# A change to a kernel

A Trainium2 kernel in raw Bass. Each change is traced through the code before it is run; then its result is given, and at the end why.

## The inputs

From the reference program:

~~~python
D_MODEL = 2048
BATCH = 1
SEQ = 256
DEPTH = 2
CHUNK = 64
Q_BLOCK = 128
EPS = 1e-6
M_HEADS = 4
M_DQK = 128
M_DV = 256
F_HEADS = 8
F_DH = 128
G_HEADS = 4
G_DK = 256
G_DV = 512
G_RANK = 16
G_TAU = 16.0
D_FF = 5632
CONV_W = 3
N_EVEN = (DEPTH + 1) // 2
N_ODD = DEPTH // 2
EVEN_SIZES = (M_HEADS * M_DQK, M_HEADS * M_DQK, M_HEADS * M_DV, M_HEADS * M_DV, 2 * M_HEADS,
              F_HEADS * F_DH, F_HEADS * F_DH, F_HEADS * F_DH, F_HEADS)
EVEN_IN = sum(EVEN_SIZES)
EVEN_OUT = M_HEADS * M_DV + F_HEADS * F_DH
ODD_SIZES = (G_HEADS * G_DK, G_HEADS * G_DK, G_HEADS * G_DV, G_HEADS * G_DV, G_RANK)
ODD_IN = sum(ODD_SIZES)
ODD_OUT = G_HEADS * G_DV
kernel_name = "hybrid_mlstm_fox_gla_convffn_block"
_drawn_inputs = setup_inputs
def setup_inputs(seed: int = 0) -> dict:
    key = jax.random.key(seed)
    ks = jax.random.split(key, 24)
    nrm = jax.random.normal
    d = D_MODEL
    x = nrm(ks[0], (BATCH, SEQ, d), jnp.float32)
    c = nrm(ks[1], (BATCH, d), jnp.float32)
    ada_w = nrm(ks[2], (DEPTH, d, 6 * d), jnp.float32) * (0.5 * d ** -0.5)
    ada_b = 0.02 * nrm(ks[3], (DEPTH, 6 * d), jnp.float32)
    norm_w = 1.0 + 0.05 * nrm(ks[4], (DEPTH, 4, d), jnp.float32)
    even_in_w = nrm(ks[5], (N_EVEN, d, EVEN_IN), jnp.float32) * d ** -0.5
    i_b = 0.1 * nrm(ks[6], (N_EVEN, M_HEADS), jnp.float32)
    f_b = jnp.linspace(3.0, 6.0, M_HEADS)[None, :] + 0.1 * nrm(ks[7], (N_EVEN, M_HEADS), jnp.float32)
    m_gate_b = jnp.concatenate([i_b, f_b], axis=-1)
    m_norm_w = 1.0 + 0.05 * nrm(ks[8], (N_EVEN, M_HEADS * M_DV), jnp.float32)
    fox_f_b = jnp.linspace(1.0, 4.0, F_HEADS)[None, :] + 0.1 * nrm(ks[9], (N_EVEN, F_HEADS), jnp.float32)
    even_out_w = nrm(ks[10], (N_EVEN, EVEN_OUT, d), jnp.float32) * EVEN_OUT ** -0.5
    odd_in_w = nrm(ks[11], (N_ODD, d, ODD_IN), jnp.float32) * d ** -0.5
    gla_a_w2 = nrm(ks[12], (N_ODD, G_RANK, G_HEADS * G_DK), jnp.float32) * G_RANK ** -0.5
    gla_a_b = 0.1 * nrm(ks[13], (N_ODD, G_HEADS * G_DK), jnp.float32)
    gla_norm_w = 1.0 + 0.05 * nrm(ks[14], (N_ODD, G_HEADS * G_DV), jnp.float32)
    odd_out_w = nrm(ks[15], (N_ODD, ODD_OUT, d), jnp.float32) * ODD_OUT ** -0.5
    ffn_in_w = nrm(ks[16], (DEPTH, d, 2 * D_FF), jnp.float32) * d ** -0.5
    ffn_conv_w = nrm(ks[17], (DEPTH, CONV_W, 1, 2 * D_FF), jnp.float32) * CONV_W ** -0.5
    ffn_conv_b = 0.02 * nrm(ks[18], (DEPTH, 2 * D_FF), jnp.float32)
    ffn_out_w = nrm(ks[19], (DEPTH, D_FF, d), jnp.float32) * D_FF ** -0.5
    return {"x": x, "c": c, "ada_w": ada_w, "ada_b": ada_b, "norm_w": norm_w,
            "even_in_w": even_in_w, "m_gate_b": m_gate_b, "m_norm_w": m_norm_w,
            "fox_f_b": fox_f_b, "even_out_w": even_out_w, "odd_in_w": odd_in_w,
            "gla_a_w2": gla_a_w2, "gla_a_b": gla_a_b, "gla_norm_w": gla_norm_w,
            "odd_out_w": odd_out_w, "ffn_in_w": ffn_in_w, "ffn_conv_w": ffn_conv_w,
            "ffn_conv_b": ffn_conv_b, "ffn_out_w": ffn_out_w}
def setup_inputs(seed=0):
    import zlib
    import numpy as np
    out = dict(_drawn_inputs(seed))
    spreads = {}
    factors = {'m_norm_w': 4.709, 'gla_a_b': 3.974, 'gla_norm_w': 3.87, 'ffn_conv_b': 3.638}
    for name, (base, spread) in spreads.items():
        noise = np.random.default_rng([zlib.crc32(name.encode()), seed]).standard_normal(out[name].shape)
        drawn = base * np.exp(spread * noise) if base else spread * noise
        out[name] = jnp.asarray(drawn.astype(out[name].dtype))
    for name, factor in factors.items():
        out[name] = (out[name] * factor).astype(out[name].dtype)
    return out
~~~

## The kernel

This version passes the check below. Parts that the changes do not touch are left out, as marked.

~~~python
from contextlib import ExitStack
import numpy as np
import concourse.bass as bass
from concourse import mybir
F32 = mybir.dt.float32
F32R = mybir.dt.float32r
U8 = mybir.dt.uint8
ALU = mybir.AluOpType
ACT = mybir.ActivationFunctionType
AX_X = mybir.AxisListType.X
P = 128
T = 256
TB = T // P
D = 2048
DK = D // P
EPS = 1e-6
LAYERS = 2
M_HEADS, M_DQK, M_DV = 4, 128, 256
F_HEADS, F_DH = 8, 128
G_HEADS, G_DK, G_DV, G_RANK, G_TAU = 4, 256, 512, 16, 16.0
D_FF = 5632
CONV_W = 3
GATES = 16
UNIT = DK * P
RAW_SLOTS, SPLIT_SLOTS = 4, 2
# ... lines 26 to 33 stand in the diff
class Phase:
    def __init__(self, kind, layer, bodies, units, ada, group=0, dest=0, side=None, side0=0):
        self.kind, self.layer, self.bodies, self.units, self.ada = kind, layer, bodies, units, ada
        self.group, self.dest, self.side, self.side0 = group, dest, side, side0
        self.per_body = sum(ada)
        self.k_units = len(range(0, FF_GROUPS[group], 4)) if kind == "ff_down" else 4
# ... lines 40 to 46 stand in the diff
        self.end = n + self.bodies * self.units
        self.a_end = a + self.bodies * self.per_body
        self.closes = self.per_body > 0 and self.a_end % PIECES == 0
        pairs += 2 * self.bodies if self.kind == "ff_up" else 0
        return self.end, t + self.bodies * self.tiles, self.a_end, pairs
    def token_unit(self, j):
        if self.kind == "mixed" and j < 8:
            return j % 2, tail(self)[0][j // 2], j < 2, j >= 6
        tile, g = divmod(j, self.k_units)
        return tile, g, g == 0, g == self.k_units - 1
    def straight(self, i):
        first = self.a0 + i * self.per_body
        return (i < self.head or i >= self.bodies - self.peel
                or any(a % PIECES in (0, PIECES - 1) for a in range(first, first + self.per_body)))
MQ, MK, MO, FQ, FK = 0, 4, 8, 16, 24
GQ, GK, GR = 0, 8, 16
# ... lines 63 to 74 stand in the diff
              Phase("ff_down", 0, 1, 12, (1, 2, 2, 1, 2, 2, 1, 2, 2, 1, 0, 0), 2),
              Phase("gates", 1, 1, 1, (0,)),
              Phase("columns", 1, 4, 4, (2,) * 4, dest=GQ, side="decay"),
# ... lines 78 to 84 left out
    for ph in phases:
        state = ph.place(*state)
        starts_gla = ph.side == "gla" and ph.side0 == 0
        ph.head = int(starts_gla or ph.sums or ph.norms or ph.kind in ("ff_up", "ff_down"))
# ... lines 89 to 95 left out
PHASES, UNITS = plan()
X_PIECES = ((0, 0, 1024), (0, 1024, 1024), (1, 0, 1024), (1, 1024, 512), (1, 1536, 512))
S_Y, S_X = 16, 24
# ... lines 99 to 104 stand in the diff
V_GNORM = V_MNORM + M_HEADS * M_DV // P
V_AB = V_GNORM + G_HEADS * G_DV // P
V_GATEB = V_AB + G_HEADS * G_DK // P
# ... lines 108 to 110 left out
V_END = V_CONV + LAYERS * FF_TILES * (CONV_W + 1)
V_AT = 32 * T
REGION = V_AT + TB * D
OWN = {("ff_up", None): 8, ("columns", "fox"): 6, ("values", "fox"): 12, ("columns", "mlstm"): 14,
       ("values", "gla"): 8, ("columns", "gla"): 8}
class Tally:
    def __init__(self, sem, start=0):
        self.sem, self.base, self.at, self.extra = sem, start, start, 0
    def tick(self, k=1):
        self.at = self.at + k
        self.extra += k
        return k
# ... lines 123 to 126 left out
        self.base, self.per, self.extra = self.at, per, 0
        self.at = self.at + i * per
    def leave(self, trips):
        assert self.extra == self.per, (self.extra, self.per)
        self.at = self.base + trips * self.per
def repeat(eng, ph, body):
    at = 0
    while at < ph.bodies:
# ... lines 135 to 137 left out
        ph.now = at
        if stop - at > 1:
            with eng.Fori(at, stop) as i:
                body(i)
            at = stop
        else:
            body(at)
# ... lines 145 to 151 stand in the diff
            return ctx.enter_context(nc.sbuf_tensor(name, shape, dt))
        def sem(name):
            return ctx.enter_context(nc.semaphore(name))
        def flat(ap):
            return ap.rearrange("p a t -> p (a t)")
        def split2(ap, b=TB):
            return ap.rearrange("p (b c) -> p b c", b=b)
        region_at = -(-nc.sbuf_base // 32) * 32
        region = sb("region", [P, REGION])
# ... lines 161 to 164 left out
        raw = sb("raw", [P, RAW_SLOTS, UNIT])
        hi = sb("hi", [P, SPLIT_SLOTS, UNIT], F32R)
        lo = sb("lo", [P, SPLIT_SLOTS, UNIT], F32R)
        piece = sb("piece", [P, ADA_SLOTS, PIECE])
        cond = sb("cond", [P, D])
        part = sb("part", [P, 2 * PIECES])
        vec = sb("vec", [P, V_END])
        mod = sb("mod", [P, SECTIONS, DK])
        alpha = sb("alpha", [P, DK])
        gamma = sb("gamma", [P, DK])
        ident = sb("ident", [P, P])
        ones = sb("ones", [P, T])
        causal = sb("causal", [P, TB, T])
        blocks = sb("blocks", [P, LEVELS, P], U8)
        gates = sb("gates", [GATES, T])
        extra = sb("extra", [P, 4 * T])
        stat = sb("stat", [P, 72])
        yf = flat(y[:, :, :])
        yt = split2(yf)
        values = split2(region[:, V_AT:REGION])
# ... lines 185 to 193 stand in the diff
        def row(k):
            return extra[0:GATES, (1 + k) * T:(2 + k) * T]
        def fox_part(k, a, b):
# ... lines 197 to 224 left out
        bank = [ctx.enter_context(nc.psum_tensor(f"bank{k}", [P, 512], F32)) for k in range(8)]
        s_raw = [sem(f"raw_ready{j}") for j in range(RAW_SLOTS)]
        s_hi = sem("hi_ready")
# ... lines 228 to 234 stand in the diff
        s_mod = sem("section_stored")
# ... lines 236 to 244 stand in the diff
        s_yg = sem("y_scaled_by_gamma")
        s_diag = sem("diagonal_ready")
        s_tp = sem("x_transposed")
        s_na = sem("normed_by_scalar")
        s_nv = sem("normed_by_vector")
        s_hh = sem("act_hi_ready")
        s_act = sem("act_ready")
# ... lines 252 to 256 left out
        s_alpha = sem("alpha_ready")
# ... lines 258 to 278 left out
        def unit(ph, i, j):
            return ph.n0 + i * ph.units + j
        def fox_pair(ph, i, j):
            return ph.side0 + (i if ph.units == 4 else j // 4), j % 4
# ... lines 283 to 314 stand in the diff
                    for j in range(ph.units):
                        n = unit(ph, i, j)
                        if not isinstance(n, int) or n + RAW_SLOTS + 1 < UNITS:
                            sp.wait_ge(s_lo, RAW_SLOTS + n + 2)
                            load_unit(n + RAW_SLOTS + 1, (ph.n0 + j + 1) % RAW_SLOTS)
                        if ph.a0 == PAUSE and ph.kind == "mixed" and j == 3:
                            sp.wait_ge(s["gla_stored"], G_HEADS)
                            for more in range(ADA_SLOTS):
# ... lines 323 to 332 stand in the diff
                    sp.dma_start(g_w2, w2_dram).then_inc(s["loaded_a_w2"], 16)
                straight = ph.per_body > 0 and ph.a_end in (PAUSE, SECTIONS * PIECES)
                kept, ph.peel = ph.peel, max(ph.peel, int(straight))
                repeat(sp, ph, body)
                ph.peel = kept
            for k, (tb, at, size) in enumerate(X_PIECES):
                sp.wait_ge(s_x, len(X_PIECES) * (2 * LAYERS - 1) + k + 1)
                sp.dma_start(out_dram[:, tb, at:at + size], x[:, tb, at:at + size]).then_inc(s_store, 16)
            sp.wait_ge(s_store, 16 * len(X_PIECES))
        @block.scalar
        def _(sc):
            def split(n, slot, raw_slot, uses):
                sc.wait_ge(s_raw[raw_slot], 16 * uses)
                sc.wait_ge(s_unit, n + 1)
                sc.activation(hi[:, slot, :], raw[:, raw_slot, :], ACT.Copy).then_inc(s_hi, 1)
            def split_next(ph, i, j):
                m = ph.n0 + j + 1
# ... lines 350 to 356 stand in the diff
                sc.activation(at_, at_, ACT.Sqrt, bias=bias, scale=scale).then_inc(s_root, 1)
            def token_root(at, size):
                root(stat[:, at:at + size], 1.0 / D, stat[:, S_EPS:S_EPS + 1])
            def square_x(q):
                for k, (tb, at, size) in enumerate(X_PIECES):
                    if q == 0:
                        sc.wait_ge(s_in["x"], 16)
                    else:
                        sc.wait_ge(s_x, len(X_PIECES) * (q - 1) + k + 1)
                    col = S_X + 3 * tb + k - 2 * tb
                    sc.activation(yt[:, tb, at:at + size], x[:, tb, at:at + size], ACT.Square,
                                  accum_out=stat[:, col:col + 1]).then_inc(s_xsq, 1)
                    if k == 1:
                        token_root(S_RHO, 1)
                token_root(S_RHO + 1, 1)
            def pre_norm(ph):
# ... lines 373 to 390 stand in the diff
                    high(p)
                scaled(4)
# ... lines 393 to 410 left out
            def gamma_row_dmas(ph, j):
                m = 2 * ph.layer + int(ph.kind == "ff_down")
                if j == 3:
                    sc.wait_ge(s_rows, m + 1)
                    sc.dma_start(row_dram.rearrange("a (k p) -> (a k) p", p=P), gamma_rows).then_inc(s_row_out, 16)
                if j == 5:
                    if ph.kind == "mixed":
                        sc.wait_ge(*((s["mlstm_stored"], 2 + M_HEADS) if ph.layer == 0 else (s["gla_stored"], G_HEADS)))
                    sc.wait_ge(s_row_out, 16 * (m + 1))
                    sc.dma_start(gamma_row, row_dram.broadcast_to([P, D])).then_inc(s_row, 16)
            def gate_ln():
                sc.wait_ge(s_evac, 2 + 1)
                sc.activation(gate_t1, gates[:, :], ACT.Abs).then_inc(s["gate_abs_exp"], 1)
                sc.wait_ge(s["gate_abs_exp"], 1)
                sc.activation(gate_t1, gate_t1, ACT.Exp, scale=-1.0).then_inc(s["gate_abs_exp"], 1)
                sc.wait_ge(s["gate_abs_exp"], 2)
                sc.activation(gate_t1, gate_t1, ACT.Ln, bias=1.0).then_inc(s["gate_log_ready"], 1)
# ... lines 428 to 430 left out
                return stat[:, c:c + 1]
            def before_split(ph, i, j):
# ... lines 433 to 438 stand in the diff
                                          scale=float(F_DH) ** -0.5).then_inc(s["fox_queries_staged"], 1)
                if ph.side == "mlstm" and j == 0:
                    sc.wait_ge(s["fox_stored"], 2 + F_HEADS)
                    sc.wait_ge(s["mlstm_stored"], 2 * (i + 1))
                    for k in range(2):
                        sc.activation(m_q(k), u_tile(MQ + 2 * i + k), ACT.Copy,
                                      scale=float(M_DQK) ** -0.5).then_inc(s["mlstm_queries_staged"], 1)
                if ph.side == "gla" and j == 0:
                    h = ph.side0 + i
                    if first_body(h):
                        sc.wait_ge(s_mac, PAUSE)
# ... lines 450 to 456 left out
            def exps(h, lv):
# ... lines 458 to 463 left out
                sc.activation(g_e[:, 0:T].rearrange("p (n c) -> p n c", c=b), halves(g_a, b, 1), ACT.Exp,
                              scale=1.0 / G_TAU)
                sc.activation(g_e[:, T:2 * T].rearrange("p (n c) -> p n c", c=b), halves(g_r, b, 0), ACT.Exp,
                              scale=1.0 / G_TAU).then_inc(s["gla_level_decays"], 1)
# ... lines 468 to 570 left out
            def gate_work(ph, j):
# ... lines 572 to 578 left out
                    gla_squares(G_HEADS)
                if ph.layer == 1 and j == 2:
# ... lines 581 to 588 stand in the diff
                sc.activation(gelu_g[:, slot, :], conv_g[:, slot, :], ACT.Gelu_apprx_tanh).then_inc(s_gelu, 1)
            def to_mid(ph, q, slot):
                sc.wait_ge(s_mul, ph.pairs + q + 3)
                sc.activation(flat(mid[:, bass.ds(q, 1), 0:T]), ff_m[:, slot, :], ACT.Copy).then_inc(s_mh, 1)
# ... lines 593 to 604 stand in the diff
                if ph.kind == "mixed":
                    gate_tail(ph)
# ... lines 607 to 633 left out
                if ph.sums:
                    square_y(ph, CHUNKS - 1)
                    token_root(S_R, TB)
# ... lines 637 to 642 stand in the diff
                    gp.wait_ge(s_in["blocks"], 16)
                    gp.tensor_copy(blocks[:, :, :].rearrange("p l t -> p (l t)"), extra[:, :])\
                      .then_inc(s["masks_ready"], 1)
                if ph.kind == "values" and ph.layer == 0 and ph.side is None:
                    gp.wait_ge(s_evac, 2 + ph.t0 + ph.tiles)
                    gp.wait_ge(s["gate_columns_ready"], 1)
                    with gp.Fori(0, F_HEADS // 2) as i:
                        gp.wait_ge(s["fox_attended"], 2 * (i + 1))
# ... lines 651 to 653 left out
                if ph.side == "mlstm":
                    gp.wait_ge(s_evac, 2 + ph.t0)
                    gp.wait_ge(s["fox_stored"], 2 + F_HEADS)
                    with gp.Fori(0, M_HEADS // 2) as i:
                        gp.wait_ge(s["mlstm_squares_summed"], 2 * (i + 1))
# ... lines 659 to 683 left out
        def _(ve):
            own = Tally(s_v)
            roots = Tally(s_root)
            def mine():
                ve.wait_ge(s_v, own.at)
            def split(n, slot, raw_slot):
                ve.wait_ge(s_hi, n + 1)
                ve.tensor_tensor(lo[:, slot, :], raw[:, raw_slot, :], hi[:, slot, :].bitcast(F32),
                                 ALU.subtract).then_inc(s_lo, 1)
            def split_next(ph, i, j):
                m = ph.n0 + j + 1
                if isinstance(i, int) and unit(ph, i, j) + 1 >= UNITS:
                    return
                split(unit(ph, i, j) + 1, m % SPLIT_SLOTS, m % RAW_SLOTS)
            def summed(src, half, at_):
                return ve.scalar_tensor_tensor(out=src, in0=src, scalar=1.0, in1=cond[:, half * PIECE:(half + 1) * PIECE],
                                               op0=ALU.mult, op1=ALU.mult, accum_out=part[:, bass.ds(at_, 1)])
            def close_section(sec):
                two = part[:, sec % 2 * PIECES:(sec % 2 + 1) * PIECES].rearrange("p (k two) -> p k two", two=2)
                ve.wait_ge(s_mac, (sec + 1) * PIECES)
                ve.tensor_tensor(mod[:, sec, :], two[:, :, 0], two[:, :, 1], ALU.add).then_inc(s_pair, 1)
                ve.wait_ge(s_pair, sec + 1)
                ve.tensor_tensor(mod[:, sec, :], mod[:, sec, :], vec[:, V_ADAB + sec * DK:V_ADAB + (sec + 1) * DK],
                                 ALU.add).then_inc(s_mod, 1)
# ... lines 708 to 712 left out
            def rooted(dst):
                ve.wait_ge(s_root, roots.step())
                ve.reciprocal(dst, dst).then_inc(s_v, own.tick())
                mine()
            def norm_weight(layer, part):
                scl = 6 * layer + 3 * part + 1
                w = V_NORM + (4 * layer + 2 * part) * DK
                ve.wait_ge(s_mod, scl + 1)
                ve.scalar_tensor_tensor(out=alpha[:, :], in0=mod[:, scl, :], scalar=1.0, in1=vec[:, w:w + DK],
                                        op0=ALU.add, op1=ALU.mult).then_inc(s_alpha, 1)
            def x_sum(q, tb):
                ve.wait_ge(s_xsq, len(X_PIECES) * q + (2, 5)[tb])
                ve.tensor_reduce(stat[:, S_RHO + tb:S_RHO + tb + 1], stat[:, S_X + 3 * tb:S_X + 3 * tb + 3], AX_X,
                                 ALU.add).then_inc(s_mean, 1)
            def x_diag(q, tb):
                rho = stat[:, S_RHO + tb:S_RHO + tb + 1]
                rooted(rho)
                ve.tensor_scalar(diag[:, tb, :], ident[:, :], rho, None, ALU.mult).then_inc(s_diag, 1)
            def pre_norm(ph):
# ... lines 732 to 747 stand in the diff
                    low(p)
                scaled(5)
# ... lines 750 to 754 left out
            def gate_weight(layer, part):
                w = V_NORM + (4 * layer + 2 * part + 1) * DK
                ve.wait_ge(s_mod, 6 * layer + 3 * part + 3)
                ve.tensor_tensor(gamma[:, :], mod[:, 6 * layer + 3 * part + 2, :], vec[:, w:w + DK],
                                 ALU.mult).then_inc(s_gamma, 1)
            def gamma_to_rows(ph):
                m = 2 * ph.layer + int(ph.kind == "ff_down")
                ve.wait_ge(s_gt, m + 1)
                ve.tensor_copy(gamma_rows, bank[4][0:DK, 0:P]).then_inc(s_rows, 1)
            def by_gamma(ph, chunk, first=0, last=TB):
                m = 2 * ph.layer + int(ph.kind == "ff_down")
                at = slice(chunk * 512, (chunk + 1) * 512)
# ... lines 767 to 1008 left out
            ve.memset(stat[:, S_X + 2:S_X + 3], 0.0)
            ve.memset(stat[:, S_EPS:S_EPS + 1], EPS).then_inc(s_v, own.tick())
            mine()
            ve.sem_inc(s_lo, RAW_SLOTS)
# ... lines 1013 to 1046 stand in the diff
                    ve.wait_ge(s["gate_transposed"], 1)
                    ve.tensor_copy(stat[:, 32:32 + TB * GATES], bank[7][:, 0:TB * GATES])\
                      .then_inc(s["gate_columns_ready"], 1)
# ... lines 1050 to 1054 left out
                def body(i, ph=ph, late_gamma=late_gamma):
                    k = 0
                    def sum_piece(k):
                        a = ph.a0 + i * ph.per_body + k
# ... lines 1059 to 1068 stand in the diff
                            split_next(ph, i, j)
                        after_split(ph, i, j)
                        if ph.kind == "mixed" and first_body(i):
# ... lines 1072 to 1148 left out
                if ph.sums:
                    post_norm(ph, between)
                else:
# ... lines 1152 to 1161 stand in the diff
                    for _ in range(3):
                        pe.matmul(bank[7][:, 0:P], ident[:, :], ident[:, :], start=True, stop=True)
            def x_first_transposes(q):
# ... lines 1165 to 1181 stand in the diff
                    i_ = pe.transpose(dst[:, sb_ * T + tb * P:sb_ * T + (tb + 1) * P],
                                      src[:, tb, sb_ * P:(sb_ + 1) * P], ident[:, :])
                return i_
# ... lines 1185 to 1292 left out
                i_.then_inc(s["gla_squares_summed"], 1)
            pe.sem_inc(s_unit, SPLIT_SLOTS)
            pe.sem_inc(s["fox_attended"], 2)
# ... lines 1296 to 1306 stand in the diff
                if ph.side == "fox" and ph.side0 == 0:
                    pe.wait_ge(s["gate_rows_ready"], 1)
                    for tb in range(TB):
# ... lines 1310 to 1312 left out
                def columns(ph, i, j, slot):
                    pe.wait_ge(s_evac, ph.t0 + i * ph.tiles + j + 1)
                    dst = bank[2 * ((ph.t0 + j) % 2)][:, 0:T]
                    for at in range(DK):
                        kt = at
                        if first_body(i) and j == 0 and ph.norms and kt % 2 == 0:
# ... lines 1319 to 1325 stand in the diff
                        pe.matmul(dst, w_hi, act[:, kt, 0:T], start=at == 0, stop=False)
                        pe.matmul(dst, w_hi, act[:, kt, T:2 * T], start=False, stop=False)
                        i_ = pe.matmul(dst, w_lo, act[:, kt, 0:T], start=False, stop=at == DK - 1)
                    return i_
                def tokens(ph, i, j, slot):
                    tile, group, opens, closes = ph.token_unit(j)
                    tile_no = ph.t0 + tile
                    src = mid if ph.kind == "ff_down" else act
                    if opens:
                        pe.wait_ge(s_evac, ph.t0 + i * ph.tiles + tile + 1)
                    if ph.kind == "mixed" and first_body(i) and tile == 0:
                        pe.wait_ge(s["gated_lo_ready"], 4 * ph.layer + j // 2 + 1)
                    for q in range(4):
                        kt = 4 * group + q
                        if ph.kind == "ff_down" and first_body(i) and tile == 0:
                            pe.wait_ge(s_mid, ph.pairs - FF_GROUPS[ph.group] + kt + 1)
# ... lines 1342 to 1352 left out
                def body(i, ph=ph):
                    for j in range(ph.units):
                        slot = (ph.n0 + j) % SPLIT_SLOTS
# ... lines 1356 to 1375 left out
def kernel(x, c, ada_w, ada_b, norm_w, even_in_w, m_gate_b, m_norm_w, fox_f_b, even_out_w, odd_in_w, gla_a_w2,
# ... lines 1377 to 1379 left out
    (x, c, ada_w, ada_b, norm_w, even_in_w, m_gate_b, m_norm_w, fox_f_b, even_out_w, odd_in_w, gla_a_w2, gla_a_b,
     gla_norm_w, odd_out_w, ffn_in_w, ffn_conv_w, ffn_conv_b, ffn_out_w) = (
        np.asarray(v) for v in (x, c, ada_w, ada_b, norm_w, even_in_w, m_gate_b, m_norm_w, fox_f_b, even_out_w,
# ... lines 1383 to 1389 stand in the diff
    units = np.zeros((UNITS, P, UNIT), np.float32)
    n = 0
    for layer in range(LAYERS):
# ... lines 1393 to 1409 left out
        for i in range(mixer.bodies):
            for j in range(mixer.units):
                chunk, group = mixer.token_unit(j)[0:2]
# ... lines 1413 to 1430 left out
    vec = np.zeros((P, V_END), np.float32)
# ... lines 1432 to 1445 left out
    for tb in range(TB):
        causal[:, tb][tok[None, :] > (tok[tb * P:(tb + 1) * P])[:, None]] = NEG
    blocks = np.zeros((P, LEVELS, P), np.float32)
    a, b = np.arange(P)[:, None], np.arange(P)[None, :]
    blocks[:, 0][a == b] = 1
    for lv in range(1, LEVELS):
        size = 1 << (lv - 1)
# ... lines 1453 to 1458 stand in the diff
        "x_in": np.ascontiguousarray(x[0].reshape(TB, P, D).transpose(1, 0, 2)),
        "identity": np.eye(P, dtype=np.float32),
# ... lines 1461 to 1472 left out
~~~

## The check

Each version is built for the chip and then run in the instruction-level simulator with its race detector on. The run must end, and the outputs must be finite and agree with the reference within bounds. A version can fail by a data race, a semaphore race, a deadlock, NaN or inf, wrong values, a read of memory that it has not written, or a refusal by the build. The simulator fills memory that was never written with NaN and refuses most reads of bytes that still belong to an earlier tile.

## Change 1, to the kernel above

~~~diff
--- before.py
+++ after.py
@@ -26,8 +26,9 @@
 PIECE = 1024
 PIECES = D // P * (D // PIECE)
 SECTIONS = 6 * LAYERS
-ADA_SLOTS = 2
+ADA_SLOTS, EARLY_SLOTS = 2, 4
 HEAD_SLOTS = 8
+HEAD_USES = DK // RAW_SLOTS
 FF_GROUPS = (16, 16, 12)
 LEVELS = 8
 NEG = -1e30
@@ -40,7 +41,7 @@
         self.tokens = kind in ("values", "mixed", "ff_down")
         self.tiles = units // self.k_units if self.tokens else units
         self.sums = kind == "mixed" or (kind == "ff_down" and group == len(FF_GROUPS) - 1)
-        self.norms = kind == "gates" or (kind == "ff_up" and group == 0)
+        self.norms = (kind == "gates" and layer == 1) or (kind == "ff_up" and group == 0)
         self.peel = self.head = 0
     def place(self, n, t, a, pairs):
         self.n0, self.t0, self.a0, self.pairs = n, t, a, pairs
@@ -63,12 +64,11 @@
 def plan():
     no, down = (0,) * 4, (1, 2, 2, 1) * 4
     phases = [Phase("gates", 0, 1, 1, (0,)),
-              Phase("columns", 0, 4, 4, (2,) * 4, dest=FQ),
-              Phase("values", 0, 1, 8, (2, 1) * 4, dest=M_HEADS * M_DV),
-              Phase("columns", 0, 2, 4, (2,) * 4, dest=MQ, side="fox"),
-              Phase("values", 0, 1, 8, (2,) * 8, side="fox", side0=2),
-              Phase("columns", 0, 2, 4, (1,) * 4, dest=MO, side="mlstm"),
-              Phase("mixed", 0, 1, 16, (0, 0, 0, 0, 1, 1, 1, 1, 1, 2, 2, 1, 1, 1, 0, 0)),
+              Phase("values", 0, 1, 8, (2,) * 8, dest=M_HEADS * M_DV),
+              Phase("columns", 0, 2, 4, (3,) * 4, dest=MQ, side="fox"),
+              Phase("values", 0, 1, 8, (3, 2) * 4, side="fox", side0=2),
+              Phase("columns", 0, 2, 4, (2,) * 4, dest=MO, side="mlstm"),
+              Phase("mixed", 0, 1, 16, (0, 0, 0, 1, 1, 2, 2, 2, 2, 2, 2, 2, 2, 2, 0, 0)),
               Phase("ff_up", 0, 8, 4, (1,) * 4, 0), Phase("ff_down", 0, 1, 16, down, 0),
               Phase("ff_up", 0, 8, 4, (1,) * 4, 1), Phase("ff_down", 0, 1, 16, down, 1),
               Phase("ff_up", 0, 6, 4, (1,) * 4, 2),
@@ -99,6 +99,15 @@
 S_R, S_RHO, S_EPS, S_WARM = 64, 66, 68, 69
 CHUNKS = D // 512
 PAUSE = next(ph for ph in PHASES if ph.side == "gla").a0
+EARLY_END = next(ph for ph in PHASES if ph.side == "mlstm").a0
+assert (EARLY_END - 2 * PIECES) % EARLY_SLOTS == 0
+def piece_slot(ph, k):
+    a = ph.a0 - 2 * PIECES + k
+    if ph.a0 < EARLY_END:
+        assert ph.bodies == 1 or ph.per_body % EARLY_SLOTS == 0
+        return a % EARLY_SLOTS, a // EARLY_SLOTS, ph.per_body // EARLY_SLOTS
+    early = EARLY_END - 2 * PIECES
+    return ((a - early) % ADA_SLOTS, early // EARLY_SLOTS + (a - early) // ADA_SLOTS, ph.per_body // ADA_SLOTS)
 V_ADAB = 0
 V_NORM = V_ADAB + SECTIONS * DK
 V_MNORM = V_NORM + LAYERS * 4 * DK
@@ -145,7 +154,7 @@
             at += 1
 def first_body(i):
     return isinstance(i, int) and i == 0
-def program(nc, w_dram, ada_dram, c_dram, vec_dram, x_dram, ident_dram, causal_dram, blocks_dram, w2_dram, row_dram,
+def program(nc, w_dram, head_dram, ada_dram, c_dram, vec_dram, x_dram, ident_dram, causal_dram, blocks_dram, w2_dram, row_dram,
             out_dram):
     with ExitStack() as ctx:
         def sb(name, shape, dt=F32):
@@ -185,9 +194,11 @@
         conv_a, conv_g, gelu_g, ff_m = (split2(region[:, V_AT + k * 2 * T:V_AT + (k + 1) * 2 * T], 2)
                                         for k in range(4))
         diag = split2(region[:, V_AT:V_AT + T])
+        zeros = region[0:1, V_AT + 5 * T:V_AT + 7 * T]
         junk = region[:, V_AT + T:V_AT + 5 * T]
         gamma_rows = region[0:DK, V_AT + 7 * T:V_AT + 7 * T + P]
         gamma_row = region[:, V_AT + 8 * T:V_AT + 16 * T]
+        pieces = [piece[:, 0, :], piece[:, 1, :], yf[:, 0:PIECE], yf[:, PIECE:2 * PIECE]]
         gate_t1 = region[0:GATES, MO * T:(MO + 1) * T]
         gate_t2 = region[0:GATES, (MO + 1) * T:(MO + 2) * T]
         gate_rows = extra[0:GATES, 0:T]
@@ -228,7 +239,7 @@
         s_lo = sem("lo_ready")
         s_unit = sem("unit_done")
         s_evac = sem("tile_evacuated")
-        s_piece = [sem(f"piece_ready{j}") for j in range(ADA_SLOTS)]
+        s_piece = [sem(f"piece_ready{j}") for j in range(EARLY_SLOTS)]
         s_head = [sem(f"head_piece_ready{j}") for j in range(HEAD_SLOTS)]
         s_mac = sem("piece_summed")
         s_pair = sem("section_halves_added")
@@ -236,9 +247,20 @@
         s_in = {k: sem(f"loaded_{k}") for k in ("c", "vec", "x", "ident", "causal", "blocks")}
         s_cond = sem("cond_ready")
         s_ones = sem("ones_ready")
+        s_zeros = sem("zeros_ready")
         s_v = sem("vector_step")
         s_mean = sem("mean_square_ready")
         s_root = sem("root_ready")
+        s_xt = sem("head_transposed")
+        s_xta = sem("head_transposed_copied_by_scalar")
+        s_xtv = sem("head_transposed_copied_by_vector")
+        s_hmod = sem("head_modulation_ready")
+        s_hn = sem("head_normed")
+        s_hhi = sem("head_act_hi_ready")
+        s_hact = sem("head_act_ready")
+        s_slab = sem("head_unit_done")
+        s_hea = sem("head_evacuated_by_scalar")
+        s_hev = sem("head_evacuated_by_vector")
         s_xsq = sem("x_squares_summed")
         s_yt = sem("y_first_tokens_ready")
         s_ysq = sem("y_squares_summed")
@@ -283,32 +305,38 @@
         @block.sync
         def _(sp):
             sp.dma_start(cond[:, :], c_dram.broadcast_to([P, D])).then_inc(s_in["c"], 16)
-            def head_load(i, j):
-                src = ada_dram[bass.ds(i * HEAD_SLOTS + j, 1)].rearrange("a p n -> p (a n)")
-                sp.dma_start(region[:, j * PIECE:(j + 1) * PIECE], src).then_inc(s_head[j], 16)
-            for j in range(HEAD_SLOTS):
-                head_load(0, j)
-            sp.dma_start(vec[:, :], vec_dram).then_inc(s_in["vec"], 16)
             sp.dma_start(x[:, :, :], x_dram).then_inc(s_in["x"], 16)
             sp.dma_start(ident[:, :], ident_dram).then_inc(s_in["ident"], 16)
-            with sp.Fori(1, 2 * PIECES // HEAD_SLOTS) as i:
-                for j in range(HEAD_SLOTS):
-                    sp.wait_ge(s_mac, (i - 1) * HEAD_SLOTS + j + 1)
-                    head_load(i, j)
             def load_unit(n, slot):
                 src = w_dram[bass.ds(n, 1)].rearrange("a p n -> p (a n)")
                 sp.dma_start(raw[:, slot, :], src).then_inc(s_raw[slot], 16)
             def load_piece(a, slot):
                 src = ada_dram[bass.ds(a, 1)].rearrange("a p n -> p (a n)")
-                sp.dma_start(piece[:, slot, :], src).then_inc(s_piece[slot], 16)
-            for n in range(RAW_SLOTS):
-                load_unit(n, n)
+                sp.dma_start(pieces[slot], src).then_inc(s_piece[slot], 16)
+            for kt in range(DK):
+                for k in range(4):
+                    at, slot = 4 * kt + k, (4 * kt + k) % HEAD_SLOTS
+                    if at >= HEAD_SLOTS:
+                        sp.wait_ge(s_mac, at - HEAD_SLOTS + 1)
+                    src = ada_dram[PIECES * (1 - k // 2) + 2 * kt + k % 2]
+                    sp.dma_start(region[:, slot * PIECE:(slot + 1) * PIECE], src).then_inc(s_head[slot], 16)
+                if kt == 0:
+                    sp.dma_start(vec[:, :], vec_dram).then_inc(s_in["vec"], 16)
+                if kt >= RAW_SLOTS:
+                    sp.wait_ge(s_slab, kt - RAW_SLOTS + 1)
+                sp.dma_start(raw[:, kt % RAW_SLOTS, :], head_dram[kt]).then_inc(s_raw[kt % RAW_SLOTS], 16)
             for a in range(ADA_SLOTS):
                 load_piece(2 * PIECES + a, a)
             sp.dma_start(causal[:, :, :], causal_dram).then_inc(s_in["causal"], 16)
-            sp.dma_start(extra[:, :], blocks_dram).then_inc(s_in["blocks"], 16)
+            for n in range(RAW_SLOTS):
+                sp.wait_ge(s_slab, DK - RAW_SLOTS + n + 1)
+                load_unit(n, n)
+            sp.wait_ge(s_hact, DK)
+            for a in range(ADA_SLOTS, EARLY_SLOTS):
+                load_piece(2 * PIECES + a, a)
             sp.wait_ge(s_lo, RAW_SLOTS + 1)
             load_unit(RAW_SLOTS, 0)
+            sp.dma_start(extra[:, :], blocks_dram).then_inc(s_in["blocks"], 16)
             for ph in PHASES:
                 def body(i, ph=ph):
                     k = 0
@@ -323,10 +351,17 @@
                                 load_piece(PAUSE + more, more)
                         for _ in range(ph.ada[j]):
                             a = ph.a0 + i * ph.per_body + k
-                            if not isinstance(a, int) or not (a + ADA_SLOTS >= SECTIONS * PIECES
-                                                              or PAUSE <= a + ADA_SLOTS < PAUSE + ADA_SLOTS):
+                            if ph.a0 < EARLY_END:
+                                ahead = EARLY_SLOTS
+                                slot = piece_slot(ph, k)[0]
+                                wanted = not isinstance(a, int) or a + ahead < EARLY_END + ADA_SLOTS
+                            else:
+                                ahead, slot = ADA_SLOTS, k % ADA_SLOTS
+                                wanted = not isinstance(a, int) or not (a + ahead >= SECTIONS * PIECES
+                                                                        or PAUSE <= a + ahead < PAUSE + ADA_SLOTS)
+                            if wanted:
                                 sp.wait_ge(s_mac, a + 1)
-                                load_piece(a + ADA_SLOTS, k % ADA_SLOTS)
+                                load_piece(a + ahead, slot)
                             k += 1
                 if ph.kind == "gates" and ph.layer == 1:
                     sp.wait_ge(s["mlstm_stored"], 2 + M_HEADS)
@@ -350,7 +385,7 @@
                 if isinstance(i, int) and unit(ph, i, j) + 1 >= UNITS:
                     return
                 split(unit(ph, i, j) + 1, m % SPLIT_SLOTS, m % RAW_SLOTS,
-                      m // RAW_SLOTS + i * (ph.units // RAW_SLOTS) + 1)
+                      HEAD_USES + m // RAW_SLOTS + i * (ph.units // RAW_SLOTS) + 1)
             means = Tally(s_mean)
             def root(at_, scale=1.0, bias=0.0):
                 sc.wait_ge(s_mean, means.step())
@@ -373,18 +408,18 @@
                 q = 2 * ph.layer + int(ph.kind == "ff_up")
                 sh = 6 * ph.layer + 3 * int(ph.kind == "ff_up")
                 def scaled(p):
-                    sc.wait_ge(s_tp, 8 * q + p + 1)
+                    sc.wait_ge(s_tp, 8 * (q - 1) + p + 1)
                     for kt in (2 * p, 2 * p + 1):
                         i_ = sc.activation(y[:, kt, :], bank[4 + p % 4][:, (kt % 2) * T:(kt % 2 + 1) * T], ACT.Identity,
                                            bias=mod[:, sh, kt:kt + 1], scale=alpha[:, kt:kt + 1])
                     i_.then_inc(s_na, 1)
                 def high(p):
                     if p % 2 == 0:
-                        sc.wait_ge(s_na, 4 * q + p // 2 + 1)
+                        sc.wait_ge(s_na, 4 * (q - 1) + p // 2 + 1)
                     else:
-                        sc.wait_ge(s_nv, 4 * q + p // 2 + 1)
+                        sc.wait_ge(s_nv, 4 * (q - 1) + p // 2 + 1)
                     sc.activation(act[:, 2 * p:2 * p + 2, 0:T], y[:, 2 * p:2 * p + 2, :], ACT.Copy).then_inc(s_hh, 1)
-                sc.wait_ge(s_alpha, q + 1)
+                sc.wait_ge(s_alpha, q)
                 for p in (0, 2):
                     scaled(p)
                 for p in (0, 1):
@@ -433,6 +468,7 @@
                 if ph.side == "fox":
                     pair, r = fox_pair(ph, i, j)
                     if r == 0:
+                        sc.wait_ge(s_hea, 4)
                         sc.wait_ge(s["gate_columns_ready"], 1)
                         for k in range(2):
                             sc.activation(fox_q(k), u_tile(FQ + 2 * pair + k), ACT.Copy,
@@ -581,8 +617,30 @@
                     gla_root(G_HEADS)
                 if ph.layer == 1 and j == 4:
                     gated_to_act(ph, 3)
-            sc.wait_ge(s_in["c"], 16)
-            sc.activation(cond[:, :], cond[:, :], ACT.Silu).then_inc(s_cond, 1)
+            def head():
+                sc.wait_ge(s_in["c"], 16)
+                sc.activation(cond[:, :], cond[:, :], ACT.Silu).then_inc(s_cond, 1)
+                square_x(0)
+                for b in range(0, 8, 2):
+                    sc.wait_ge(s_xt, b + 1)
+                    sc.activation(y[:, 2 * b:2 * b + 2, :], split2(bank[b][:, :]), ACT.Copy).then_inc(s_xta, 1)
+                for kt in range(DK):
+                    b = kt // 2
+                    if b % 2 == 0:
+                        sc.wait_ge(s_xta, b // 2 + 1)
+                    else:
+                        sc.wait_ge(s_xtv, b // 2 + 1)
+                    sc.wait_ge(s_hmod, kt + 1)
+                    sc.activation(y[:, kt, :], y[:, kt, :], ACT.Identity, bias=mod[:, 0, kt:kt + 1],
+                                  scale=alpha[:, kt:kt + 1]).then_inc(s_hn, 1)
+                    sc.wait_ge(s_hn, kt + 1)
+                    sc.activation(act[:, kt, 0:T], y[:, kt, :], ACT.Copy).then_inc(s_hhi, 1)
+                split(0, 0, 0, HEAD_USES + 1)
+                sc.wait_ge(s_slab, DK)
+                for b in range(0, 8, 2):
+                    at = (FQ + 2 * b) * T
+                    sc.activation(region[:, at:at + 2 * T], bank[b][:, :], ACT.Copy).then_inc(s_hea, 1)
+            head()
             def gelu(ph, q, slot):
                 sc.wait_ge(s_evac, 2 + ph.t0 + 2 * q + 2)
                 sc.wait_ge(s_mul, ph.pairs + q + 1)
@@ -593,12 +651,8 @@
             for ph in PHASES:
                 if ph.norms:
                     q = 2 * ph.layer + int(ph.kind == "ff_up")
-                    if q > 0:
-                        split_next(ph, 0, 0)
+                    split_next(ph, 0, 0)
                     square_x(q)
-                    if q == 0:
-                        split(0, 0, 0, 1)
-                        split_next(ph, 0, 0)
                     pre_norm(ph)
                 if ph.kind == "values" and ph.layer == 0 and ph.side is None:
                     gate_ln()
@@ -637,6 +691,7 @@
         @block.gpsimd
         def _(gp):
             gp.memset(ones[:, :], 1.0).then_inc(s_ones, 1)
+            gp.memset(zeros, 0.0).then_inc(s_zeros, 1)
             gp.sem_inc(s_mul, 2)
             for ph in PHASES:
                 if ph is PHASES[0]:
@@ -732,16 +787,16 @@
                 q = 2 * ph.layer + int(ph.kind == "ff_up")
                 sh = 6 * ph.layer + 3 * int(ph.kind == "ff_up")
                 def scaled(p):
-                    ve.wait_ge(s_tp, 8 * q + p + 1)
+                    ve.wait_ge(s_tp, 8 * (q - 1) + p + 1)
                     for kt in (2 * p, 2 * p + 1):
                         i_ = ve.tensor_scalar(y[:, kt, :], bank[4 + p % 4][:, (kt % 2) * T:(kt % 2 + 1) * T],
                                               alpha[:, kt:kt + 1], mod[:, sh, kt:kt + 1], ALU.mult, ALU.add)
                     i_.then_inc(s_nv, 1)
                 def low(p):
-                    ve.wait_ge(s_hh, 8 * q + p + 1)
+                    ve.wait_ge(s_hh, 8 * (q - 1) + p + 1)
                     ve.tensor_tensor(act[:, 2 * p:2 * p + 2, T:2 * T], y[:, 2 * p:2 * p + 2, :],
                                      act[:, 2 * p:2 * p + 2, 0:T].bitcast(F32), ALU.subtract).then_inc(s_act, 1)
-                ve.wait_ge(s_alpha, q + 1)
+                ve.wait_ge(s_alpha, q)
                 for p in (1, 3):
                     scaled(p)
                 for p in (0, 1):
@@ -1013,34 +1068,55 @@
             ve.sem_inc(s_evac, 2)
             ve.sem_inc(s["fox_stored"], 2)
             ve.sem_inc(s["mlstm_stored"], 2)
-            ve.wait_ge(s_cond, 1)
-            for sec in range(2):
-                trips = PIECES // HEAD_SLOTS
-                def eight_pieces(i, sec=sec, trips=trips):
-                    for j in range(HEAD_SLOTS):
-                        ve.wait_ge(s_head[j], 16 * (i + sec * trips + 1))
-                        summed(region[:, j * PIECE:(j + 1) * PIECE], j % 2, (i + sec * trips) * HEAD_SLOTS + j)\
+            def head_modulation(kt):
+                ve.wait_ge(s_mac, 4 * kt + 4)
+                for sec in (1, 0):
+                    two = part[:, sec * PIECES + 2 * kt:sec * PIECES + 2 * kt + 2]
+                    i_ = ve.scalar_tensor_tensor(out=mod[:, sec, kt:kt + 1], in0=two[:, 0:1], scalar=two[:, 1:2],
+                                                 in1=vec[:, V_ADAB + sec * DK + kt:V_ADAB + sec * DK + kt + 1],
+                                                 op0=ALU.add, op1=ALU.add)
+                i_.then_inc(s_v, own.tick())
+                mine()
+                ve.scalar_tensor_tensor(out=alpha[:, kt:kt + 1], in0=mod[:, 1, kt:kt + 1], scalar=1.0,
+                                        in1=vec[:, V_NORM + kt:V_NORM + kt + 1], op0=ALU.add,
+                                        op1=ALU.mult).then_inc(s_hmod, 1)
+            def head_low(kt):
+                ve.wait_ge(s_hhi, kt + 1)
+                ve.tensor_tensor(act[:, kt, T:2 * T], y[:, kt, :], act[:, kt, 0:T].bitcast(F32),
+                                 ALU.subtract).then_inc(s_hact, 1)
+            def head():
+                ve.wait_ge(s_in["ident"], 16)
+                for tb in range(TB):
+                    x_sum(0, tb)
+                    x_diag(0, tb)
+                ve.wait_ge(s_cond, 1)
+                for kt in range(DK):
+                    for k in range(4):
+                        at, slot = 4 * kt + k, (4 * kt + k) % HEAD_SLOTS
+                        sec = 1 - k // 2
+                        ve.wait_ge(s_head[slot], 16 * (at // HEAD_SLOTS + 1))
+                        summed(region[:, slot * PIECE:(slot + 1) * PIECE], k % 2, sec * PIECES + 2 * kt + k % 2)\
                           .then_inc(s_mac, 1)
-                eight_pieces(0)
-                if sec > 0:
-                    ve.wait_ge(s_in["ident"], 16)
-                    x_sum(0, 0)
-                    x_diag(0, 0)
-                    x_sum(0, 1)
-                    x_diag(0, 1)
-                    ve.wait_ge(s_in["vec"], 16)
-                    close_section(0)
-                with ve.Fori(1, trips) as i:
-                    eight_pieces(i)
-            split(0, 0, 0)
-            split_next(PHASES[0], 0, 0)
-            close_section(1)
-            norm_weight(0, 0)
+                    if kt == 0:
+                        ve.wait_ge(s_in["vec"], 16)
+                    head_modulation(kt)
+                    if kt == 0:
+                        for b in range(1, 8, 2):
+                            ve.wait_ge(s_xt, b + 1)
+                            ve.tensor_copy(y[:, 2 * b:2 * b + 2, :], split2(bank[b][:, :])).then_inc(s_xtv, 1)
+                    else:
+                        head_low(kt - 1)
+                head_low(DK - 1)
+                split(0, 0, 0)
+                ve.wait_ge(s_slab, DK)
+                for b in range(1, 8, 2):
+                    at = (FQ + 2 * b) * T
+                    ve.tensor_copy(region[:, at:at + 2 * T], bank[b][:, :]).then_inc(s_hev, 1)
+            head()
             for ph in PHASES:
                 if ph.norms:
                     pre_norm(ph)
-                    if ph is not PHASES[0]:
-                        split_next(ph, 0, 0)
+                    split_next(ph, 0, 0)
                 if ph.kind == "values" and ph.layer == 0 and ph.side is None:
                     gate_rows_ready()
                 if ph.side == "fox" and ph.side0 == 0:
@@ -1059,10 +1135,10 @@
                         first = isinstance(a, int) and a % PIECES == 0
                         if first and (k > 0 or ph.side == "mlstm" or not first_body(i)):
                             close_section(a // PIECES - 1)
-                        ve.wait_ge(s_piece[k % ADA_SLOTS],
-                                   16 * ((ph.a0 - 2 * PIECES + k) // ADA_SLOTS + i * (ph.per_body // ADA_SLOTS) + 1))
+                        slot, use, per_body = piece_slot(ph, k)
+                        ve.wait_ge(s_piece[slot], 16 * (use + i * per_body + 1))
                         start_ = (ph.a0 + ph.now * ph.per_body + k) % (2 * PIECES) - ph.now * ph.per_body
-                        summed(piece[:, k % ADA_SLOTS, :], k % 2, start_ + i * ph.per_body).then_inc(s_mac, 1)
+                        summed(pieces[slot], k % 2, start_ + i * ph.per_body).then_inc(s_mac, 1)
                     for j in range(ph.units):
                         before_split(ph, i, j)
                         if not (ph.norms and first_body(i) and j == 0):
@@ -1152,10 +1228,32 @@
                     between()
         @block.tensor
         def _(pe):
-            def x_block(p, kt, tb):
+            def x_block(to, kt, tb):
                 at = (kt % 2) * T + tb * P
-                return pe.matmul(bank[4 + p % 4][:, at:at + P], x[:, tb, kt * P:(kt + 1) * P], diag[:, tb, :],
-                                 start=True, stop=True)
+                return pe.matmul(to[:, at:at + P], x[:, tb, kt * P:(kt + 1) * P], diag[:, tb, :], start=True, stop=True)
+            def head():
+                for tb in range(TB):
+                    pe.wait_ge(s_diag, tb + 1)
+                for kt in range(DK):
+                    for tb in range(TB):
+                        i_ = x_block(bank[kt // 2], kt, tb)
+                    if kt % 2 == 1:
+                        i_.then_inc(s_xt, 1)
+                pe.wait_ge(s_xta, 4)
+                pe.wait_ge(s_xtv, 4)
+                pe.wait_ge(s_zeros, 1)
+                for b in range(8):
+                    pe.matmul(bank[b][:, :], ones[0:1, 0:P], zeros, start=True, stop=False)
+                for kt in range(DK):
+                    pe.wait_ge(s_raw[kt % RAW_SLOTS], 16 * (kt // RAW_SLOTS + 1))
+                    pe.wait_ge(s_hn, kt + 1)
+                    for c in range(DK):
+                        i_ = pe.matmul(bank[c // 2][:, (c % 2) * T:(c % 2 + 1) * T],
+                                       raw[:, kt % RAW_SLOTS, c * P:(c + 1) * P], y[:, kt, :],
+                                       start=False, stop=kt == DK - 1 and c % 2 == 1)
+                    i_.then_inc(s_slab, 1)
+                pe.wait_ge(s_hact, DK)
+                pe.wait_ge(s_hea, 1)
             def keep_busy(q):
                 for k in range(4):
                     pe.wait_ge(s_x, len(X_PIECES) * (q - 1) + k + 1)
@@ -1165,17 +1263,17 @@
                 for tb in range(TB):
                     pe.wait_ge(s_diag, TB * q + tb + 1)
                     for kt in range(DK // 2):
-                        i_ = x_block(kt // 2, kt, tb)
+                        i_ = x_block(bank[4 + kt // 2], kt, tb)
                         if tb == TB - 1 and kt % 2 == 1:
                             i_.then_inc(s_tp, 1)
             def x_transposes(q, p):
                 if p % 2 == 0:
-                    pe.wait_ge(s_na, 4 * q + (p - 4) // 2 + 1)
+                    pe.wait_ge(s_na, 4 * (q - 1) + (p - 4) // 2 + 1)
                 else:
-                    pe.wait_ge(s_nv, 4 * q + (p - 4) // 2 + 1)
+                    pe.wait_ge(s_nv, 4 * (q - 1) + (p - 4) // 2 + 1)
                 for kt in (2 * p, 2 * p + 1):
                     for tb in range(TB):
-                        i_ = x_block(p, kt, tb)
+                        i_ = x_block(bank[4 + p % 4], kt, tb)
                 i_.then_inc(s_tp, 1)
             def transposes(dst, src):
                 for tb, sb_ in ((0, 0), (1, 0), (1, 1)):
@@ -1296,11 +1394,14 @@
             pe.sem_inc(s["mlstm_squares_summed"], 2)
             pe.wait_ge(s_ones, 1)
             pe.wait_ge(s_in["ident"], 16)
+            head()
             for ph in PHASES:
+                if ph is PHASES[1]:
+                    pe.wait_ge(s_hea, 4)
+                    pe.wait_ge(s_hev, 4)
                 if ph.norms:
                     q = 2 * ph.layer + int(ph.kind == "ff_up")
-                    if q > 0:
-                        keep_busy(q)
+                    keep_busy(q)
                     x_first_transposes(q)
                     for p in (4, 5):
                         x_transposes(q, p)
@@ -1319,7 +1420,7 @@
                             q = 2 * ph.layer + int(ph.kind == "ff_up")
                             if kt in (2, 4):
                                 x_transposes(q, 5 + kt // 2)
-                            pe.wait_ge(s_act, 8 * q + kt // 2 + 1)
+                            pe.wait_ge(s_act, 8 * (q - 1) + kt // 2 + 1)
                         if ph.side == "gla" and at == DK // 2:
                             gla_midway(ph, i, j)
                         w_hi, w_lo = hi[:, slot, kt * P:(kt + 1) * P], lo[:, slot, kt * P:(kt + 1) * P]
@@ -1383,7 +1484,7 @@
                                 odd_in_w, gla_a_w2, gla_a_b, gla_norm_w, odd_out_w, ffn_in_w, ffn_conv_w,
                                 ffn_conv_b, ffn_out_w))
     even, odd = even_in_w[0], odd_in_w[0]
-    parts = [[("gates", (3072, 3080), (6152, 6160)), ("columns", (3080, 4104), (4104, 5128)), ("values", (5128, 6152)),
+    parts = [[("gates", (3072, 3080), (6152, 6160)), ("values", (5128, 6152)),
               ("columns", (0, 512), (512, 1024)), ("values", (1024, 2048)), ("columns", (2048, 3072))],
              [("gates", (6144, 6160)), ("columns", (0, 1024), (1024, 2048)), ("values", (2048, 4096)),
               ("columns", (4096, 6144))]]
@@ -1453,6 +1554,7 @@
         blocks[:, lv][(a // size % 2 == 0) & (b // size == a // size + 1)] = 1
     arrays = {
         "w_units": units,
+        "head_units": np.ascontiguousarray(even[:, 3080:5128].reshape(DK, P, D)),
         "ada_pieces": np.ascontiguousarray(ada),
         "c_row": np.ascontiguousarray(c),
         "vectors": vec,
~~~

### Trace

1. The diff, hunk by hunk.
- Constants: `EARLY_SLOTS`, `HEAD_USES` = 4; `norms` no longer holds for layer 0's gates.
- Plan: the `FQ` columns phase is gone and the `ada` counts change. `piece_slot` is new.
- Views: `zeros`, and `pieces` with two slots in `yf`. Semaphores: four `s_piece`, `s_zeros`, and the head's ten.
- Sync: head pieces interleave with `head_dram` slabs into `raw`; early pieces rotate over four slots.
- Scalar: `pre_norm` counts use `q - 1`; new `head()`; a fox wait on `s_hea`.
- GpSimd: memset of `zeros`.
- Vector: `head_modulation`, `head_low` and `head` replace the two section loops, `close_section(0)`, `close_section(1)` and `norm_weight(0, 0)`. `sum_piece` uses `piece_slot`.
- Tensor: `x_block` takes its bank; new `head()` over eight banks; counts use `q - 1`.
- Host: `parts` and `head_units`.

2. The plan in numbers. `PIECES` is 16 * 2 = 32, so phases start at a = 64. Gates adds 0, values 16 (64..79), fox columns 2 * 12 (80..103), fox values 20 (104..123), mlstm 16 (124..139), mixed 20 (140..159). The end is 160, equal to the old sum 64+32+12+16+16+8+12. `EARLY_END` = 124, and 124 - 64 = 60 divides by 4, so the assert holds.

3. Does the head sync queue wait in a cycle? At kt=0 it loads four pieces, `vec` and slab 0. At kt=2 piece 8 needs `s_mac` 1. At kt=4 slab 4 needs `s_slab` 1, which needs slab 0 and `s_hn` 1; that needs `s_hmod` 1 from pieces 0..3. At kt=15, slab 15 needs `s_slab` 12. Everything waited on comes from earlier loads. Closed.

4. Is `y` safe through the head? `square_x(0)` writes squares over `yt`. `x_sum(0, 1)` waits for `s_xsq` 5, `s_diag` 2 follows, and the PE waits for it before the x blocks. Copies wait for `s_xt` b+1, so the squares are finished. Scalar normalises tile kt after `s_xta` or `s_xtv`, and after `s_hmod` kt+1. The PE waits for `s_hn` kt+1, and Vector's low part for `s_hhi` kt+1. Closed.

5. Are the PSUM sums right? After `s_xta` 4 and `s_xtv` 4, a K=1 product of `ones` and `zeros` with `start=True` covers all 512 columns of each bank and sets their bits. The Trainium skill's PSUM page says that a later matmul without the first flag adds where the bit is set, so both 256-column halves accumulate over 16 slabs. `zeros` sits at `V_AT + 5T`, beyond the head slots (0..8191), diag and junk, and `s_zeros` orders it. Bank c//2 holds columns c for `FQ + c`, matching `even[:, 3080:5128]`. Closed.

6. Does evacuation overwrite pieces? Region tiles 16..31 are head slots 4..7. Both engines wait for `s_slab` 16, which rests on `s_hn` 16, `s_hmod` 16 and `s_mac` 64. The gates matmul uses bank 0 after `s_hea` 1, and `PHASES[1]` waits for all eight evacuations. Scalar staging of pair 1 reads Vector's tiles; `gate_columns_ready` is signalled by Vector after the PE's gate work, later than its head writes. Closed.

7. Raw counts. Each slot gets four slab loads; unit 0 waits for 16 * 5, and `split_next` adds `HEAD_USES`. Unit n waits for `s_slab` 13+n before its load. `load_unit(4, 0)` waits for `s_lo` 5 = 4 seeded + split(0). Closed.

8. Early pieces. Slots 2 and 3 are DMAs into `y` tiles 0..7 after `s_slab` 16 and `s_hact` 16, so head readers are done. Fox columns body 0 starts at offset 16, giving slots k % 4, use 4, three per body; body 1 begins at use 7. The last loads, a+4 = 124 and 125, go to slots 0 and 1, used 15 times already, matching `early // EARLY_SLOTS` = 15. Whether hidden fox code uses `y` cannot be read, as the alias lines are left out.

9. The removed calls and their waits. `close_section(0)` and `close_section(1)` each did `.then_inc(s_pair, 1)` and `.then_inc(s_mod, 1)`. `norm_weight(0, 0)` added one to `s_alpha`; its later waits became `s_alpha, q`, so that count is consistent. Are `s_pair` and `s_mod` replaced? `head_modulation` increments only `s_v` and `s_hmod`; `head_low` only `s_hact`; the rest of Vector's head only `s_mac`, `s_xtv`, `s_hev`, `s_diag`, `s_mean`, `s_v`, and `s_lo` in `split`. The seeds printed just before are `s_lo`, `s_evac`, `fox_stored`, `mlstm_stored`. Neither count is restored.

10. Who needs them first? Values phase: a=64 has k=0, `side` None and `first_body`, so nothing closes. Fox columns body 0 covers 80..91. Body 1 covers 92..103 and contains 95 and 96, so `straight` makes it a plain body with integer a. At k=4, a=96, `first` is true and `close_section(2)` runs. `ve.wait_ge(s_mac, 96)` passes with 64 head pieces and 32 more. The add then increments `s_pair` from 0 to 1, and the next line is `ve.wait_ge(s_pair, sec + 1)`, which is a wait for 3.

11. Could another increment supply the missing two? `close_section` is unchanged, and in the passing version its own calls for 0, 1, 2 gave exactly 1, 2, 3. No changed line adds any, and a left-out line could help only by a surplus seed that the old exact counts never needed. Vector stops there, so the later `close_section` calls on the same queue cannot raise the count.

12. Consequence. Vector's queue holds all following splits and evacuations, so Scalar, PE and sync stall in turn. Even past the `s_pair` waits, `gate_weight` in the mixed phase would wait for `s_mod` 3 with only sections 2 and 3 counted, that is 2.

13. Ranking. The stop at `s_pair` 3 against 1 is met on every schedule, in the second fox columns body. The head before it traces clean for data and semaphore order. The unseen use of `y` by fox work is the only earlier possibility, and it is unsupported by printed lines. The forecast is a hang.

Verdict before the run: it deadlocks (chance of passing: 4 in 100).

### Result

The version deadlocked.

~~~text
DeadlockException: Deadlock detected!
simulate(): machine quiescent with 33 timeline(s) still parked — deadlock:
  core 0 I-1804: parked on SemWait { wait: SyncWait { sync_type: semaphore, id: 180, ant_name: Some("fox_transposed"), wait_mode: sem_ge_imm, wait_value: Some(3), wait_reg: None }, receive_overhead_ns: 8 }
  core 0 I-19772: parked on SemWait { wait: SyncWait { sync_type: semaphore, id: 182, ant_name: Some("fox_attended"), wait_mode: sem_ge_reg, wait_value: None, wait_reg: Some("Pool_tmp_3761") }, receive_overhead_ns: 8 }
  core 0 I-317: parked on SemWait { wait: SyncWait { sync_type: semaphore, id: 120, ant_name: Some("piece_summed"), wait_mode: sem_ge_imm, wait_value: Some(97), wait_reg: None }, receive_overhead_ns: 0 }
  core 0 I-4673: parked on SemWait { wait: SyncWait { sync_type: semaphore, id: 121, ant_name: Some("section_halves_added"), wait_mode: sem_ge_imm, wait_value: Some(3), wait_reg: None }, receive_overhead_ns: 7 }
[cut]
~~~

## Trying a fix

Steps 9 to 11 found this. Vector is parked in `close_section(2)` on `section_halves_added` 3, with a count of 1. Sync's `piece_summed` 97 is its wait for piece a = 96, which Vector sums only after that close. The `fox_transposed` and `fox_attended` waits likely follow; the message is cut.

~~~diff
--- before.py
+++ after.py
@@ -1108,4 +1108,6 @@
                         head_low(kt - 1)
                 head_low(DK - 1)
+                ve.sem_inc(s_pair, 2)
+                ve.sem_inc(s_mod, 2)
                 split(0, 0, 0)
                 ve.wait_ge(s_slab, DK)
~~~

Two counts on each semaphore stand for sections 0 and 1. The last `head_modulation` has waited for both stores, so they are truthful. `close_section(2)` then reaches `s_pair` 3, and ff_up's `norm_weight` finds `s_mod` 5 after sections 2, 3 and 4. Both increments precede every later wait on Vector's queue. The remaining risk is a second fault the stop hid, above all early pieces in `y` beside left-out fox or mLSTM aliases. Chance of passing: 77 in 100.

The patched version passed the check.

The run confirms that the two missing counts on each semaphore were the whole fault under the check; the patched version was not run on a chip. The patch cures it: both increments follow `head_modulation(DK - 1)`, whose `mine()` waits for the stores of sections 0 and 1. It gives up no overlap and no part of the change. The forecast's doubt about `y` rested on left-out aliases, and the check found no fault there.

## Why change 1 failed

The rule comes from the code: `close_section(sec)` waits on an absolute count, `ve.wait_ge(s_pair, sec + 1)`, so by then `s_pair` must already hold one count for every earlier section, whichever instruction adds it. Before the change, `close_section(0)` and `close_section(1)` supplied those counts, and `s_mod` rose with them.

A chip would hang as well (not run): the count can never reach its target, and the Trainium skill's page on debugging hangs names unsatisfiable semaphore waits as a cause.

The trace in hindsight. Steps 9 and 10 decided it, and both hold. Step 11 allowed for an increment on a left-out line; the deadlock settles that none supplied the missing two. Step 8 left open whether hidden fox code uses `y`, and step 6 partly leans on unprinted gate code; the patched version differs only by the two increments and passes, so neither doubt is a fault under the check, though that says nothing about a chip. The trace named no second fault beyond the matching `s_mod` shortfall in step 12, which the patched version also makes up.

To carry over. When a change replaces calls that also count on a semaphore, list every increment those calls made and recount each remaining wait that uses an absolute index, here `sec + 1`, at its first surviving call.
